# A change to a kernel

A Trainium2 kernel in raw Bass. Each change is traced through the code before it is run; then its result is given, and at the end why.

## The inputs

From the reference program:

~~~python
D_MODEL = 1024
BATCH = 1
SEQ = 256
DEPTH = 2
GRID_W = 64
CTX_LEN = 256
EPS = 1e-6
POOL_WIDTH = 512
POOL_WINDOWS = (2, 4, 8, 16)
POOL_GROUP = POOL_WIDTH // len(POOL_WINDOWS)
HY_WIDTH = 512
HY_EMB = 33
HY_BANDS = (HY_EMB - 1) // 2
HY_FILTER_HIDDEN = 64
MLA_HEADS = 8
QK_NOPE = 64
QK_ROPE = 32
QK_DIM = QK_NOPE + QK_ROPE
V_HEAD = 64
Q_LORA = 384
KV_LORA = 256
MLA_SCALE = QK_DIM ** -0.5
ROPE_BASE = 10000.0
Q_BLOCK = 128
D_FF = 4 * D_MODEL
N_BRANCH = 3
N_MOD = 6
OFF_POOL = 0
OFF_HY = OFF_POOL + POOL_WIDTH
OFF_Q = OFF_HY + 3 * HY_WIDTH
OFF_KV = OFF_Q + Q_LORA
OFF_GATE = OFF_KV + KV_LORA + QK_ROPE
D_IN = OFF_GATE + N_BRANCH * D_MODEL
kernel_name = 'hybrid_pool_hyena_mla_prefix_dit'
~~~

The reference program's inputs, by name, type and shape:

~~~text
x: float32 [1, 256, 1024]
c: float32 [1, 1024]
ctx: float32 [1, 256, 1024]
c_ctx: float32 [1024]
w_mod: float32 [2, 1024, 6144]
b_mod: float32 [2, 6144]
norm1_g: float32 [2, 1024]
norm2_g: float32 [2, 1024]
w_in: float32 [2, 1024, 5792]
pool_w: float32 [2, 4, 128, 128]
pool_scale: float32 [2, 512]
pool_out: float32 [2, 512, 1024]
hy_conv_w: float32 [2, 3, 1536]
hy_conv_b: float32 [2, 1536]
hy_f_w1: float32 [2, 33, 64]
hy_f_b1: float32 [2, 64]
hy_f_freq1: float32 [2, 64]
hy_f_w2: float32 [2, 64, 64]
hy_f_b2: float32 [2, 64]
hy_f_freq2: float32 [2, 64]
hy_f_w3: float32 [2, 64, 1024]
hy_decay: float32 [2, 2, 512]
hy_bias: float32 [2, 512]
hy_out: float32 [2, 512, 1024]
q_norm_g: float32 [2, 384]
w_uq: float32 [2, 384, 768]
kv_norm_g: float32 [2, 256]
w_ukv: float32 [2, 256, 1024]
w_o: float32 [2, 512, 1024]
w_out: float32 [2, 1024, 1024]
w_ff1: float32 [2, 1024, 4096]
w_ff2: float32 [2, 4096, 1024]
final_g: float32 [1024]
~~~

## The kernel

This version passes the check below. Parts that the changes do not touch are left out, as marked.

~~~python
import numpy as np
import concourse.bass as bass
from concourse import mybir
from contextlib import ExitStack
D = 1024
KB = D // 128
GATE_PARTS = {"c0": 0, "c1": 4, "a0": 0, "a1": 2, "a2": 5, "b0": 0, "b1": 3, "b2": 6}
B_PARTS = ((("b0",), ("b1",)), (("b0", "b1"),))
SEQ = 256
CTX = 256
T = SEQ + CTX
DEPTH = 2
EPS = 1e-6
POOL_WINDOWS = (2, 4, 8, 16)
HY = 512
HYB = HY // 128
# ... lines 17 to 31 left out
OFF_Q = OFF_HY + 3 * HY
# ... lines 33 to 50 left out
    for layer in range(DEPTH):
# ... lines 52 to 73 left out
        self.layer, self.name = layer, name
# ... lines 75 to 79 left out
        self.after = [[] for _ in range(self.mains)]
# ... lines 81 to 84 left out
    for layer, name, pattern in _phases():
# ... lines 86 to 161 left out
FILT = 4 * HY
# ... lines 163 to 168 left out
def backbone(nc, x_in, units_in, pairs_in, mod_units_in, params_in, consts_in, fwd_in, inv_in, counts_in, emb_in, f_w12_in,
             f_w3_in, decay_in, filt_scratch, out):
# ... lines 171 to 173 left out
    with ctx:
        def alloc(scope, name, shape, dt=F):
            return scope.enter_context(nc.sbuf_tensor(name, [128, *shape], dt))
# ... lines 177 to 181 left out
        def sems(name, n=DEPTH):
            return [sem(f"{name}_{i}") for i in range(n)]
# ... lines 184 to 206 left out
        def param(name, *shape):
            at, n = _COLS[name]
            v = params[:, at:at + n]
            if len(shape) == 2:
                return v.rearrange("p (a b) -> p a b", b=shape[1])
            if len(shape) == 3:
                return v.rearrange("p (a b c) -> p a b c", b=shape[1], c=shape[2])
            return v
        gains = param("gain", 4, KB, 2)
        final_g = param("final_g")
        pool_scale = param("pool_scale", DEPTH, 4)
        conv_w = param("conv_w", DEPTH, 3, 3 * HYB)
        conv_b = param("conv_b", DEPTH, 3 * HYB)
        hy_bias = param("hy_bias", DEPTH, HYB)
        q_g = param("q_g", DEPTH, QB)
        kv_g = param("kv_g", DEPTH, KVB)
        b_mod = param("b_mod", GROUPS, KB, 2)
        f_b, f_freq = param("f_b"), param("f_freq")
        neg_t, not_first, eps = param("neg_t"), param("not_first"), param("eps")
        ident, ones, rot = consts[:, 0:128], consts[:, 128:256], consts[:, 256:384]
        cos, sin = consts[:, 384:384 + SEQ], consts[:, 384 + SEQ:384 + 2 * SEQ]
        pick = consts[:, 384 + 2 * SEQ:384 + 2 * SEQ + 8]
        pick_sum = consts[:, 384 + 2 * SEQ + 8:384 + 2 * SEQ + 10]
        KBYTE = 256
        alloc(ctx, "pad", (32,))
        with ExitStack() as s:
            lat_sq = alloc(s, "lat_sq", (QB + KVB, T))
            alloc(s, "pad_a1", (6 * KBYTE,))
            cqh = alloc(s, "cqh", (QB, T), R)
            cql = alloc(s, "cql", (QB, T), R)
            rq = alloc(s, "rq", (T,))
            rkv = alloc(s, "rkv", (T,))
            ckh = alloc(s, "ckh", (KVB, T), R)
            ckl = alloc(s, "ckl", (KVB, T), R)
            ftab0 = alloc(s, "ftab0", (2, FTAB))
            alloc(s, "pad_a2", (4 * KBYTE,))
            k_pe_raw = alloc(s, "k_pe_raw", (T,))
            f_w12 = alloc(s, "f_w12", (2, DEPTH * HIDDEN))
            f_w3 = alloc(s, "f_w3", (2 * HY,))
            f_arg = alloc(s, "f_arg", (SEQ,))
            f_turn = alloc(s, "f_turn", (SEQ,))
            f_hid = f_turn
            f_hid2 = alloc(s, "f_hid2", (SEQ,))
            emb = f_hid2
            envelope = alloc(s, "envelope", (DEPTH, 2, 2 * HY))
            f_even = [alloc(s, "f_even", (2, HY)), mod_ring[:, 0, :].rearrange("p (a b) -> p a b", b=HY)]
# ... lines 253 to 258 stand in the diff
            pairs_1 = alloc(s, "pairs_1", (KB, 256))
        pair_slots = [pairs_0[:, 0, :, :], pairs_0[:, 1, :, :], pairs_1[:, :, :],
                      mod_ring[:, :, :].rearrange("p a b -> p (a b)").rearrange("p (k c) -> p k c", c=256)]
        with ExitStack() as s:
            alloc(s, "pad_n", (16 * KBYTE,))
            normed = alloc(s, "normed", (KB, T))
        with ExitStack() as s:
            alloc(s, "pad_r", (40 * KBYTE,))
            q_pe = alloc(s, "q_pe", (2, T))
            k_pe = alloc(s, "k_pe", (T,))
        with ExitStack() as s:
            sig = alloc(s, "sig", (KB, T))
            probs = alloc(s, "probs", (4, T))
            probs_t01 = alloc(s, "probs_t", (2, 4, SEQ))
            fh_of = by_layer(s, "fh", 4, (0, SHIFT))
            fl_of = by_layer(s, "fl", 4, (0, SHIFT))
            q_t = alloc(s, "q_t", (HEADS, T))
            k_t = alloc(s, "k_t", (HEADS, T))
            v_t = alloc(s, "v_t", (T // 128, HEADS * VH))
            probs_t2 = alloc(s, "probs_t2", (4, SEQ))
            probs_t = [probs_t01[:, 0, :, :], probs_t01[:, 1, :, :], probs_t2]
            roped = sq[:, :, :].rearrange("p a (b t) -> p a b t", t=SEQ)
        with ExitStack() as s:
            alloc(s, "pad_c", (16 * KBYTE,))
            y = alloc(s, "y", (KB, T))
            alloc(s, "pad_d", (16 * KBYTE + 2 * ROOM,))
            padded = alloc(s, "padded", (4, 2, SEQ + 2 * PAD))
            sums = alloc(s, "sums", (2, 2, SEQ + 2 * PAD))
            uh = alloc(s, "uh", (4, T), R)
            ul = alloc(s, "ul", (4, T), R)
            counts = alloc(s, "counts", (4, 2, SEQ))
            gated = alloc(s, "gated", (2, T))
        with ExitStack() as s:
            alloc(s, "pad_e", (32 * KBYTE,))
            z_t = alloc(s, "z_t", (T // 128, HY))
            alloc(s, "pad_f", (4 * KBYTE + 2 * ROOM,))
            spec_tmp = alloc(s, "spec_tmp", (2, HY))
            x0 = alloc(s, "x0", (HYB, T))
            z = alloc(s, "z", (HYB, T))
            spec = alloc(s, "spec", (4, HY))
            ftab = alloc(s, "ftab", (2, FTAB))
            itab = alloc(s, "itab", (4, HALF))
            filt = alloc(s, "filt", (4, HY))
            halves = alloc(s, "halves", (4, HY))
            conv_v = sq[:, 0, :]
            mixh_of, mixl_of = ([v.rearrange("p a b -> p (a b)").rearrange("p (s c t) -> p s c t", s=2, t=SEQ) for v in at]
                                for at in (fh_of, fl_of))
# ... lines 306 to 316 left out
            gap_top = alloc(s, "gap_top", (1024,))
        with ExitStack() as s:
            gap_sig = alloc(s, "gap_sig", (4, 1024))
        with ExitStack() as s:
            alloc(s, "pad_h", (64 * KBYTE + 2 * ROOM,))
            gap_relu = alloc(s, "gap_relu", (7, 1024))
        gap_slots = {"w_out": [gap_hy[:, a, :] for a in range(9)] + [gap_top[:, :]] + [gap_sig[:, a, :] for a in range(4)],
                     "ff2b": [gap_xl[:, a, :] for a in range(4)] + [gap_relu[:, a, :] for a in range(7)]}
        S_BANKS = (4, 5, 2, 3)
        KV1_BANK = 4
        IN_NORM = [PHASES[1, "kv"].g0 + j for j in range(2)]
        def latent_bank(i):
            p = PHASES[1, "q"]
            return (2 + p.dve0 % 2, 2 + (p.dve0 + 1) % 2, 6, 0, 1)[i]
        def pooled_bank(p, g):
            return 2 + (p.dve0 + g) % 2 if g < 2 else 4 + g
        neg_max, row_sum = small[:, 8:12], small[:, 12:16]
        ps = ctx.enter_context(nc.psum_tensor("ps", [128, 8, 512], F))
        params_in_s, consts_in_s, h_in_s = sem("params_loaded"), sem("consts_loaded"), sems("h_loaded", 4)
        sine_in_s, f_w3_in_s, ftab_in_s = sem("sine_inputs_loaded"), sem("f_w3_loaded"), sem("ftab_loaded")
        decay_in_s = sems("decay_loaded")
        unit_loaded = sems("unit_loaded", SLOTS)
        hi_ready, lo_ready = sem("weight_hi_ready"), sem("weight_lo_ready")
        unit_done = sem("unit_multiplied")
        part_done = sem("part_multiplied")
        act_bank_free = sem("act_bank_free")
        dve_bank_free = sem("dve_bank_free")
        pair_loaded = sems("pair_loaded", PAIR_SLOTS)
        pair_done, pair_copied, pair_turned = sem("pair_multiplied"), sem("pair_rows_copied"), sem("pair_rows_turned")
        pair_added, pair_ready = sem("pair_added"), sem("pair_ready")
        x_squared, x_full = sem("x_squared"), sem("x_full_ready")
        x_paired, idle_clear = sem("x_paired"), sem("idle_tile_clear")
        mod_loaded = sems("mod_unit_loaded", MOD_SLOTS)
        gap_loaded = sem("gap_units_loaded")
        mod_done = sem("mod_unit_multiplied")
        mod_copied = sem("mod_rows_copied")
        mod_turned = sem("mod_rows_turned")
        mod_ready = sem("mod_ready")
        silu_sig, silu_clear, silu_ready = (sem(n) for n in ("silu_sig", "silu_clear", "silu_ready"))
        h_squared, squares_added, sumsq_ready = sem("h_squared"), sem("squares_added"), sem("sumsq_ready")
        last_squared = sem("last_block_squared")
        std_ready, rstd_ready = sem("std_ready"), sem("rstd_ready")
        normed_dve, normed_pool = sem("normed_by_vector"), sem("normed_by_gpsimd")
        x_hi, x_split = sem("x_hi_ready"), sem("x_split")
        dve_step = sem("dve_step")
        pool_step = sem("pool_step")
# ... lines 363 to 369 stand in the diff
        lat_sumsq, lat_std, lat_rstd = sems("lat_sumsq"), sems("lat_std"), sems("lat_rstd")
        kpe_rotated, kpe_ready, kpe_spread = sem("kpe_rotated"), sem("kpe_ready"), sems("kpe_spread")
        q_ctx_ready = sem("q_ctx_ready")
        qpe_rotated, q_ready = sem("qpe_rotated"), sem("q_ready")
        scores_ready, max_ready, exp_done, probs_ready = (sems(n) for n in ("scores_ready", "max_ready", "exp_done", "probs_ready"))
        transposed, pt_act, pv_done, o_ready = (sems(n) for n in ("transposed", "pt_act", "pv_done", "o_ready"))
        y_added = sems("y_added")
        y_hi, y_split = sems("y_hi"), sems("y_split")
        counts_loaded, pool_mean, u_hi, u_split = (sems(n) for n in ("counts_loaded", "pool_mean", "u_hi", "u_split"))
        pads_clear, pool_hi = sem("pads_clear"), sems("pool_hi")
        tables_loaded = sem("tables_loaded")
        conv_mid, zv_ready, z_transposed, z_copied = (sems(n) for n in ("conv_mid", "zv_ready", "z_transposed", "z_copied"))
        z_spec, z_cross, spec_ready, conv_done, hy_mixed, hy_hi, hy_ready = (sems(n) for n in ("z_spec", "z_cross", "spec_ready", "conv_done", "hy_mixed", "hy_hi", "hy_ready"))
        odd_copied, halves_ready, filt_ready, spec_joined = sem("odd_copied"), sem("halves_ready"), sem("filt_ready"), sem("spec_joined")
        gain_ready = sem("final_gain_ready")
        relu2_ready, hid_hi, hid_ready = sem("relu2_ready"), sem("hid_hi"), sem("hid_ready")
        out_stored = sem("out_stored")
        def streams(layer):
            return [(0, slice(0, SEQ)), (1, slice(SEQ, T))] if layer == 0 else [(0, slice(0, SEQ))]
        def drained(layer, name, count=None):
            p = PHASES[layer, name]
            return 2 + (p.act0 if name in BY_ACT else p.dve0) + (p.results if count is None else count)
        def mod_slot(i):
            if i in GAP_SLOTS:
                layer, name, slot = GAP_SLOTS[i]
                return gap_slots[name][slot], gap_loaded, 16 * GAP_COUNTS[layer, name]
            r = RING.index(i)
            return mod_ring[:, r % MOD_SLOTS, :], mod_loaded[r % MOD_SLOTS], 16 * (r // MOD_SLOTS + 1)
        def mod_bank(v):
            return 4 + v % 2
        def vectors_ready(engine, count):
            engine.wait_ge(mod_ready, count - MOD_FIRST // KB)
        def unit_width(g):
            return UNIT_WIDTHS.get(g, 1024)
        def wait_result(engine, p, j, i):
            if i == p.per_unit - 1:
                engine.wait_ge(unit_done, p.g0 + j + 1)
            else:
                engine.wait_ge(part_done, p.part0 + j * (p.per_unit - 1) + i + 1)
        def width(layer):
            return T if layer == 0 else SEQ
        def gate_drained(layer, b, m):
            return drained(layer, f"gate_{b}0", m + 1)
        def by_stream(v):
            return v.rearrange("p (s t) -> p s t", t=SEQ)
        NORM_T = (T, T, T, SEQ, SEQ)
# ... lines 416 to 473 left out
        def _(pool):
# ... lines 475 to 479 left out
            pool.dma_start(emb[0:HY_EMB, :], emb_in).then_inc(sine_in_s, 16)
            pool.dma_start(f_w12[:, :, :], f_w12_in).then_inc(sine_in_s, 16)
            pool.dma_start(consts[:, :], consts_in).then_inc(consts_in_s, 16)
            pool.wait_ge(h_in_s[3], 16)
            pool.dma_start(f_w3[:, :], f_w3_in).then_inc(f_w3_in_s, 16)
            pool.dma_start(decay[:, :], decay_in[0:1, :].broadcast_to([128, 2 * HY])).then_inc(decay_in_s[0], 16)
            pool.wait_ge(pair_loaded[1], 16)
            pool.dma_start(ftab0[:, :, :], fwd_in).then_inc(ftab_in_s, 16)
            def squares(v, layer=None, name=None):
                n = NORM_T[v]
                for m in range(KB - 1):
                    pool.wait_ge(dve_bank_free, drained(layer, name, m + 1))
                    if m == 0:
                        pool.tensor_tensor(sq_sum[:, 0:n], h[:, 0, 0:n], h[:, 0, 0:n], ALU.mult).then_inc(squares_added, 1)
                        continue
                    pool.tensor_tensor(sq[:, m % 2, 0:n], h[:, m, 0:n], h[:, m, 0:n], ALU.mult).then_inc(h_squared, 1)
                    if m == KB - 2:
                        continue
                    pool.wait_ge(h_squared, squared_before(v) + m)
                    pool.wait_ge(squares_added, added_before(v) + m)
                    pool.tensor_tensor(sq_sum[:, 0:n], sq_sum[:, 0:n], sq[:, m % 2, 0:n], ALU.add).then_inc(squares_added, 1)
            def apply_rstd(v):
                pool.wait_ge(rstd_ready, parts_before(v + 1))
                for m in BY_POOL:
                    pool.wait_ge(gain_ready, m + 1)
                    pool.tensor_tensor(gained[:, m, :], gained[:, m, :], rstd[:, 0:SEQ], ALU.mult).then_inc(normed_pool, 1)
            def add_branch(layer, name):
                n = width(layer)
                for m in range(KB):
                    pool.wait_ge(dve_bank_free, drained(layer, name, m + 1))
                    pool.tensor_tensor(y[:, m, 0:n], y[:, m, 0:n], gated[:, m % 2, 0:n], ALU.add).then_inc(y_added[layer], 1)
            def filter_parts(f):
                for tb in range(2):
                    pool.wait_ge(f_weighted, 4 * tb + 3 + f)
                    if f:
                        pool.wait_ge(pair_done, KB)
                    e = envelope[:, f, tb, :]
                    pool.tensor_tensor(f_even[f][:, tb, :], e[:, 0:HY], e[:, HY:], ALU.add).then_inc(f_parts, 1)
                    pool.tensor_tensor(f_odd[f][:, tb, :], e[:, 0:HY], e[:, HY:], ALU.subtract).then_inc(f_parts, 1)
            def filter_abs_sum(f):
                for tb in range(2):
                    pool.wait_ge(f_abs, 2 * f + tb + 1)
                    e = envelope[:, f, tb, :]
                    chained(pool.tensor_tensor(e[:, 0:HY], e[:, 0:HY], e[:, HY:], ALU.add))
                pool.tensor_tensor(envelope[:, f, 0, 0:HY], envelope[:, f, 0, 0:HY], envelope[:, f, 1, 0:HY], ALU.add)                    .then_inc(f_summed, 1)
            pool.wait_ge(f_env, 2)
            pool.dma_start(decay[:, :], decay_in[1:2, :].broadcast_to([128, 2 * HY])).then_inc(decay_in_s[1], 16)
# ... lines 527 to 537 stand in the diff
                n = width(layer)
                ns = n // SEQ
                if ns == 2:
                    pool.wait_ge(dve_bank_free, drained(layer, "uq", 2))
                    for hd in range(HEADS):
                        pool.tensor_copy(q_t[NOPE:QK, hd, SEQ:T], q_pe[32 * (hd % 4):32 * (hd % 4) + 32, hd // 4, SEQ:T])\
                            .then_inc(q_ctx_ready, 1)
                pool.wait_ge(o_ready[layer], HEADS // 2 * ns)
                pool.dma_start(counts[:, :, :, :], counts_in).then_inc(counts_loaded[layer], 16)
                pool.memset(padded[:, :, :, 0:PAD], 0.0).then_inc(pads_clear, 1)
                pool.memset(padded[:, :, :, PAD + SEQ:], 0.0).then_inc(pads_clear, 1)
                pool.wait_ge(counts_loaded[layer], 16)
                pool.wait_ge(pads_clear, 2 * layer + 2)
                for g, w in enumerate(POOL_WINDOWS):
                    pool.wait_ge(act_bank_free, drained(layer, "pool", g + 1))
                    if g:
                        pool.wait_ge(pool_mean[layer], g)
                    src, step, length = padded[:, g, 0:ns, :], 1, SEQ + 2 * PAD
                    for b in range(g + 1):
                        length -= step
                        dst = sums[:, b % 2, 0:ns, :]
                        chained(pool.tensor_tensor(dst[:, :, 0:length], src[:, :, 0:length],
                                                   src[:, :, step:step + length], ALU.add))
                        src, step = dst, 2 * step
                    at = PAD - w // 2
                    mean = sums[:, (g + 1) % 2, 0:ns, 0:SEQ]
                    chained(pool.tensor_tensor(mean, src[:, :, at:at + SEQ], counts[:, g, 0:ns, :], ALU.mult))
                    own = padded[:, g, 0:ns, PAD:PAD + SEQ]
                    pool.tensor_tensor(own, mean, own, ALU.subtract).then_inc(pool_mean[layer], 1)
# ... lines 567 to 574 stand in the diff
                pool.wait_ge(tables_loaded, 48 * layer + 48)
                for part in range(2):
                    even, odd = halves[:, 2 * part, :], halves[:, 2 * part + 1, :]
                    pool.tensor_tensor(filt[:, 2 * part, :], even, odd, ALU.add).then_inc(filt_ready, 1)
                    pool.tensor_tensor(filt[:, 2 * part + 1, :], even, odd, ALU.subtract).then_inc(filt_ready, 1)
                add_branch(layer, "hy_out")
                squares(2 * layer + 1, layer, "w_out")
                squares(2 * layer + 2, layer, "ff2b")
                if layer == DEPTH - 1:
                    apply_rstd(2 * layer + 2)
        @block.scalar
        def _(act):
            steps = [0]
            def chained(instruction):
                steps[0] += 1
                instruction.then_inc(act_step, 1)
                act.wait_ge(act_step, steps[0])
            def split(g):
                if g >= UNITS:
                    return
                if g >= SLOTS:
                    act.wait_ge(unit_done, g - SLOTS + 1)
                act.wait_ge(unit_loaded[g % SLOTS], 16 * (g // SLOTS + 1))
                n = unit_width(g)
                act.activation(wh[:, g % SLOTS, 0:n], raw[:, g % SLOTS, 0:n], ACT.Copy).then_inc(hi_ready, 1)
            def mod_events(p, j):
                for what, v in p.after[j]:
                    if what == "copy":
                        copy_mod(v)
            def copy_mod(v):
                act.wait_ge(mod_done, KB * (v + 1) - MOD_FIRST)
                if v > MOD_FIRST // KB:
                    act.wait_ge(mod_turned, v - MOD_FIRST // KB)
                act.activation(mod_rows[:, :], ps[:, mod_bank(v), 0:MOD_COLS], ACT.Copy).then_inc(mod_copied, 1)
            def hi_copy(dst, src, wait, value, signal):
                act.wait_ge(wait, value)
                act.activation(dst, src, ACT.Copy).then_inc(signal, 1)
            def std(v):
                n = NORM_T[v]
                if v:
                    act.wait_ge(dve_bank_free, drained((v - 1) // 2, "w_out" if v % 2 else "ff2b"))
                    act.wait_ge(squares_added, added_before(v + 1))
                    act.activation(sq[:, 1, 0:n], h[:, KB - 1, 0:n], ACT.Square).then_inc(last_squared, 1)
                if v == 2 * DEPTH:
                    final_gain(KB - 1)
                act.wait_ge(sumsq_ready, v + 1)
                for t in NORM_PARTS[v]:
                    act.activation(rstd[:, t], ps[:, SUMSQ_BANK[v], t], ACT.Sqrt, bias=eps[:, 0:1], scale=1.0 / D).then_inc(std_ready, 1)
            def final_gain(m):
                act.wait_ge(dve_bank_free, drained(DEPTH - 1, "ff2b", m + 1))
                act.activation(gained[:, m, :], h[:, m, 0:SEQ], ACT.Copy, scale=final_g[:, m:m + 1]).then_inc(gain_ready, 1)
# ... lines 626 to 635 left out
            def norm_hi(v, m):
                act.wait_ge(x_full, m + 1)
                n = NORM_T[v]
                act.activation(xh_of[v // 2][:, m, 0:n], normed[:, m, 0:n], ACT.Copy).then_inc(x_hi, 1)
            def norm(v):
                std(v)
                if v == 2:
                    split(IN_NORM[0])
                shift = VECTORS * (v // 2) + 3 * (v % 2)
                for part, tokens in enumerate(NORM_PARTS[v]):
                    if part:
                        split(IN_NORM[1])
                    for m in range(KB):
                        act.wait_ge(normed_dve, KB * (parts_before(v) + part) + m + 1)
                        for s in range(tokens.start // SEQ, tokens.stop // SEQ):
                            t = slice(s * SEQ, (s + 1) * SEQ)
                            last = act.activation(xh_of[v // 2][:, m, t], normed[:, m, t], ACT.Identity, bias=mods[:, shift, m, s:s + 1])
                        last.then_inc(x_hi, 1)
            def gates(layer, b):
                p = PHASES[layer, "gate_" + b]
                n = width(layer)
                m0 = GATE_PARTS[b]
                for j in range(p.mains):
                    split(p.g0 + j + AHEAD)
                    act.wait_ge(unit_done, p.g0 + j + 1)
                    act.activation(sig[:, m0 + j, 0:n], ps[:, (p.act0 + j) % 2, 0:n], ACT.Sigmoid).then_inc(act_bank_free, 1)
                    mod_events(p, j)
            def straight(layer, name):
                p = PHASES[layer, name]
                for j in range(p.mains):
                    if p.g0 + j + AHEAD not in IN_NORM:
                        split(p.g0 + j + AHEAD)
                    yield j, p
                    mod_events(p, j)
            act.wait_ge(params_in_s, 16)
            act.activation(silu[:, :, :], param("c", KB, 2), ACT.Sigmoid).then_inc(silu_sig, 1)
            act.activation(small[:, 0:1], params[:, 0:1], ACT.Copy).then_inc(act_bank_free, 2)
            def filter_sines(stage):
                act.wait_ge(f_arg_ready, stage + 1)
                act.activation((f_hid, f_hid2)[stage][:, :], f_arg[:, :], ACT.Sin).then_inc(f_sin, 1)
            def filter_envelope(f):
                act.wait_ge(decay_in_s[f], 16)
                chained(act.activation(decay[:, :], decay[:, :], ACT.Abs))
                for tb in range(2):
                    act.activation(envelope[:, f, tb, :], decay[:, :], ACT.Exp, scale=neg_t[:, tb:tb + 1]).then_inc(f_env, 1)
            def filter_absolutes(f):
                for tb in range(2):
# ... lines 683 to 692 stand in the diff
            def copy_pair(m):
                act.wait_ge(pair_done, m + 1)
                act.activation(mod_rows[:, :], ps[:, 4 + m % 2, 0:256], ACT.Copy).then_inc(pair_copied, 1)
            def lat_square(layer, i, bank, g, nt):
                act.wait_ge(unit_done, g + 1)
                act.activation(lat_sq[:, i, 0:nt], ps[:, bank, 0:nt], ACT.Square).then_inc(lat_sq_ready[layer], 1)
            for m in range(KB):
                first_square(m)
            std(0)
            copy_pair(0)
            for g in range(2):
                split(g)
            filter_sines(0)
            for m in range(KB):
                norm_full(0, m)
                norm_hi(0, m)
                if m == 0:
                    for g in range(2, WAVE):
                        split(g)
                if m + 1 < KB:
                    copy_pair(m + 1)
                if m == 2:
                    filter_sines(1)
                elif m == 1:
                    filter_envelope(0)
                elif m == 4:
                    filter_envelope(1)
            def first_square_of(j):
                lat_square(0, j, WAVE_BANKS[j], j, T)
            split(WAVE)
            first_square_of(0)
            split(WAVE + 1)
            first_square_of(1)
            filter_copy(0, 0)
            filter_copy(0, 1)
            split(WAVE + 2)
            first_square_of(2)
            first_square_of(3)
            split(WAVE + 3)
            filter_absolutes(0)
            filter_copy(0, 2)
            filter_copy(0, 3)
            lat_square(0, 4, KV1_BANK, 4, T)
            filter_absolutes(1)
            split(2 * WAVE)
            for i in range(4):
                filter_copy(1, i)
            for layer in range(DEPTH):
# ... lines 741 to 761 left out
                for hd in range(HEADS):
                    act.activation(k_t[NOPE:QK, hd, :], k_pe[0:ROPE, :], ACT.Copy).then_inc(kpe_spread[layer], 1)
# ... lines 764 to 775 left out
                for jb, (hd, s) in enumerate(jobs):
# ... lines 777 to 781 left out
                    for half in range(2 if jobs[jb][1] == 0 else 1):
                        act.activation(probs_t[jb % 3][:, 2 * half:2 * half + 2, :],
                                       ps[:, 6 + half, :].rearrange("p (k q) -> p k q", q=SEQ), ACT.Copy).then_inc(pt_act[layer], 1)
                for _ in straight(layer, "wo"):
                    pass
                for j, p in straight(layer, "pool"):
                    act.wait_ge(unit_done, p.g0 + j + 1)
                    act.wait_ge(pads_clear, 2 * layer + 2)
                    act.activation(padded[:, j, 0:ns, PAD:PAD + SEQ],
                                   ps[:, (p.act0 + j) % 2, 0:n].rearrange("p (s t) -> p s t", t=SEQ),
                                   ACT.Copy).then_inc(act_bank_free, 1)
# ... lines 793 to 799 left out
                for j, p in straight(layer, "pool_w"):
                    for g in range(4):
                        wait_result(act, p, j, g)
                        act.activation(fh_of[layer][:, g, 0:n], ps[:, pooled_bank(p, g), 0:n], ACT.Copy, scale=pool_scale[:, layer, g:g + 1])\
# ... lines 804 to 817 left out
                for tb in range(2 * ns):
                    act.wait_ge(z_transposed[layer], tb + 1)
                    act.activation(z_t[:, tb, :], ps[:, 6 + tb % 2, :], ACT.Copy).then_inc(z_copied[layer], 1)
                for s, parts in enumerate(B_PARTS[layer]):
# ... lines 822 to 825 left out
                    for part in range(2):
                        act.wait_ge(z_spec[layer], 4 * s + 2 * part + 2)
                        act.activation(halves[:, 2 * part + 1, :], ps[:, 5 + 2 * part, :], ACT.Copy).then_inc(odd_copied, 1)
# ... lines 829 to 844 left out
                for half in "ab":
                    r0 = 16 * (2 * layer + (half == "b"))
                    def hidden_hi(i, r0=r0, n=n):
                        act.wait_ge(relu2_ready, r0 + i + 3)
                        act.activation(hid_h_of[layer][:, i, 0:n], relu2[:, i % 2, 0:n], ACT.Copy).then_inc(hid_hi, 1)
# ... lines 850 to 861 left out
        def _(dve):
# ... lines 863 to 964 left out
            def filter_weighted(i):
                tb, d = divmod(i, 2)
                dve.wait_ge(f_taps, i + 1)
                for f in range(DEPTH):
                    dve.wait_ge(f_env, 2 * f + 2)
                    e = envelope[:, f, tb, d * HY:(d + 1) * HY]
# ... lines 971 to 1005 left out
            norm_lo(0, 0)
            for g in range(1, WAVE):
                split(g)
            for m in range(KB):
                if m:
                    norm_lo(0, m)
                if m + 1 < KB:
                    add_pair(m + 1)
                if m + 2 < KB:
                    norm_by_rstd(0, m + 2)
                if m == 1:
                    filter_sine_argument(1)
                elif m >= 4:
                    filter_weighted(m - 4)
            split(WAVE)
            for layer in range(DEPTH):
                n = width(layer)
                ns = n // SEQ
                latents = [(cqh, cql, q_g, j, n) for j in range(QB)] + [(ckh, ckl, kv_g, j, T) for j in range(KVB)]
                def latent(i, bank):
                    dh, dl, g, j, nt = latents[i]
                    dve.wait_ge(lat_sq_ready[layer], i + 1)
                    hi_lo(dh[:, j, 0:nt], dl[:, j, 0:nt], ps[:, bank, 0:nt], g[:, layer, j:j + 1])
                if layer == 0:
                    for i in range(WAVE):
                        latent(i, WAVE_BANKS[i])
                        if i + 1 < WAVE:
                            split(WAVE + i + 1)
                    latent(WAVE, KV1_BANK)
                    filter_l1(0)
                    split(2 * WAVE)
                    dve.wait_ge(unit_done, PHASES[0, "kpe"].g0 + 1)
                    dve.tensor_copy(k_pe_raw[0:ROPE, :], ps[0:ROPE, 2 + PHASES[0, "kpe"].dve0 % 2, :]).then_inc(dve_bank_free, 1)
                    filter_l1(1)
                else:
                    i = 0
                    for name in ("q", "kv"):
                        for _ in straight(layer, name):
                            latent(i, latent_bank(i))
                            i += 1
                    for _, _, _, bank in straight(layer, "kpe"):
                        dve.tensor_copy(k_pe_raw[0:ROPE, :], ps[0:ROPE, bank, :]).then_inc(dve_bank_free, 1)
                dve.wait_ge(lat_std[layer], 1)
                chained(dve.reciprocal(rq[:, 0:n], rq[:, 0:n]))
                chained(dve.tensor_scalar(rq[:, 0:n], rq[:, 0:n], SCALE, None, ALU.mult))
                dve.wait_ge(lat_std[layer], 3)
                dve.reciprocal(rkv[:, :], rkv[:, :]).then_inc(lat_rstd[layer], 1)
# ... lines 1053 to 1060 stand in the diff
                chained(dve.tensor_tensor(roped[0:ROPE, 1, 0, :], ps[0:ROPE, 6, 0:SEQ], sin[0:ROPE, :], ALU.mult))
                dve.tensor_tensor(k_pe[0:ROPE, 0:SEQ], roped[0:ROPE, 0, 0, :], roped[0:ROPE, 1, 0, :], ALU.add)\
                   .then_inc(kpe_ready, 1)
                dve.wait_ge(lat_rstd[layer], 2)
                for j, i, _, bank in straight(layer, "uq"):
                    b = 2 * j + i
                    if b >= 2:
                        for half in range(2):
                            rows = slice(64 * half, 64 * half + 64)
                            last = dve.tensor_tensor(q_t[0:NOPE, 2 * (b - 2) + half, 0:n], ps[rows, bank, 0:n], rq[rows, 0:n], ALU.mult)
                        last.then_inc(dve_bank_free, 1)
                    else:
                        dve.tensor_tensor(q_pe[:, b, 0:n], ps[:, bank, 0:n], rq[:, 0:n], ALU.mult).then_inc(dve_bank_free, 1)
                for j, i, _, bank in straight(layer, "ukv"):
                    if j == 0:
                        for half in range(2):
                            rows = slice(64 * half, 64 * half + 64)
                            last = dve.tensor_tensor(k_t[0:NOPE, 2 * i + half, :], ps[rows, bank, :], rkv[rows, :], ALU.mult)
                    else:
                        last = dve.tensor_scalar(v_t[:, i, :], ps[:, bank, :], small[:, 4 + i:5 + i], None, ALU.mult)
                    last.then_inc(dve_bank_free, 1)
                dve.wait_ge(qpe_rotated, layer + 1)
                dve.wait_ge(dve_bank_free, drained(layer, "uq"))
                for b in range(2):
                    dve.tensor_tensor(roped[:, 0, b, :], q_pe[:, b, 0:SEQ], cos[:, :], ALU.mult)
                    chained(dve.tensor_tensor(roped[:, 1, b, :], ps[:, 6, b * SEQ:(b + 1) * SEQ], sin[:, :], ALU.mult))
                    for i in range(4):
                        rows = slice(32 * i, 32 * i + 32)
                        done = dve.tensor_tensor(q_t[NOPE:QK, 4 * b + i, 0:SEQ], roped[rows, 0, b, :], roped[rows, 1, b, :], ALU.add)
                        if (b, i) == (1, 3):
                            done.then_inc(q_ready, 1)
                        else:
                            chained(done)
                loop(layer, "gate_c1")
                jobs = [(hd, s) for s in range(ns) for hd in range(HEADS)]
                def maxima(jb):
                    keys = T if jobs[jb][1] == 0 else CTX
                    for qb in range(2):
                        dve.wait_ge(scores_ready[layer], 2 * jb + qb + 1)
                        c = 2 * (jb % 2) + qb
                        dve.tensor_reduce(neg_max[:, c:c + 1], ps[:, S_BANKS[c], 0:keys], AX.X, ALU.max, negate=True)\
                           .then_inc(max_ready[layer], 1)
                def normalise(jb):
                    keys = T if jobs[jb][1] == 0 else CTX
                    both = row_sum[:, 2 * (jb % 2):2 * (jb % 2) + 2]
                    dve.wait_ge(exp_done[layer], 2 * jb + 2)
                    chained(dve.reciprocal(both, both))
# ... lines 1108 to 1307 left out
        def _(pe):
# ... lines 1309 to 1376 left out
                    main(p, j)
                    mod_events(p, j)
            def straight(layer, name):
                p = PHASES[layer, name]
                for j in range(p.mains):
                    pe.wait_ge(lo_ready, p.g0 + j + 1)
                    yield j, p, (p.g0 + j) % SLOTS
                    mod_events(p, j)
            def act_bank(p, i):
                pe.wait_ge(act_bank_free, p.act0 + i + 1)
                return (p.act0 + i) % 2
            def dve_bank(p, i):
                pe.wait_ge(dve_bank_free, p.dve0 + i + 1)
                return 2 + (p.dve0 + i) % 2
            def rms(v):
                n = NORM_T[v]
                pe.wait_ge(squares_added, added_before(v + 1))
                pe.matmul(ps[:, SUMSQ_BANK[v], 0:n], ones, sq_sum[:, 0:n], start=True, stop=False)
                pe.wait_ge(h_squared, squared_before(v + 1))
                pe.matmul(ps[:, SUMSQ_BANK[v], 0:n], ones, sq[:, 0, 0:n], start=False, stop=False)
                pe.wait_ge(last_squared, v)
                pe.matmul(ps[:, SUMSQ_BANK[v], 0:n], ones, sq[:, 1, 0:n], start=False, stop=True).then_inc(sumsq_ready, 1)
            def gates(layer, b):
                n = width(layer)
                def main(p, j):
                    bank = act_bank(p, j)
                    blocks(ps[:, bank, 0:n], (p.g0 + j) % SLOTS, xh_of[layer], xl_of[layer], n).then_inc(unit_done, 1)
                loop(layer, "gate_" + b, main)
            def warm(count):
                for _ in range(count):
                    pe.matmul(ps[:, 0, :], sq_sum[:, 0:128], sq_sum[:, :], start=True, stop=True)
            pe.wait_ge(idle_clear, 1)
            warm(5)
            pe.wait_ge(sine_in_s, 32)
            pe.matmul(ps[:, 7, 0:SEQ], f_w12[0:HY_EMB, 0, :], emb[0:HY_EMB, :], start=True, stop=True).then_inc(f_pre, 1)
            def filter_taps(i):
                tb, d = divmod(i, 2)
                if i:
                    pe.wait_ge(f_weighted, 2 * i)
                for f in range(DEPTH):
                    rows = slice(f * HIDDEN, (f + 1) * HIDDEN)
                    mm = pe.matmul(ps[:, 7 - f, :], f_hid2[rows, tb * 128:(tb + 1) * 128],
                                   f_w3[rows, d * HY:(d + 1) * HY], start=True, stop=True)
                mm.then_inc(f_taps, 1)
            def filter_spectrum(f, i):
                part, parity = (f_even, f_odd)[i // 2][f], i % 2
# ... lines 1423 to 1429 stand in the diff
            def filter_l1(f):
                pe.wait_ge(f_summed, f + 1)
                if f:
                    pe.wait_ge(f_l1_ready, 2 * f)
                for c in range(HYB):
                    mm = pe.matmul(ps[:, 5, 64 + HYB * f + c:65 + HYB * f + c], envelope[:, f, 0, c * 128:(c + 1) * 128], ones[:, 0:1],
                                   start=True, stop=True)
                mm.then_inc(f_l1, 1)
            pe.wait_ge(act_bank_free, 2)
            pe.wait_ge(dve_bank_free, 2)
            pe.wait_ge(consts_in_s, 16)
            warm(2)
            for c in range(4):
                pe.wait_ge(x_paired, c + 1)
                mm = pe.matmul(ps[:, SUMSQ_BANK[0], :], ones, normed[:, 2 * c, :], start=c == 0, stop=c == 3)
            mm.then_inc(sumsq_ready, 1)
            pe.wait_ge(silu_ready, 1)
            pair(0)
            turn_pair(0)
            pair(1)
            warm(3)
            pe.wait_ge(f_sin, 1)
            pe.matmul(ps[:, 7, 0:SEQ], f_w12[:, 1, :], f_hid[:, :], start=True, stop=True).then_inc(f_pre, 1)
            first = [(g, WAVE_BANKS[g]) for g in range(WAVE)]
            for m in range(KB):
                if m + 1 < KB:
                    turn_pair(m + 1)
                wave_step(0, m, first[:2], T, (x_split, 0))
                if m + 2 < KB:
                    pair(m + 2)
                wave_step(0, m, first[2:], T, (x_split, 0))
                if m == 3:
                    pe.wait_ge(f_w3_in_s, 16)
                    pe.wait_ge(f_sin, 2)
                if 3 <= m < 7:
                    filter_taps(m - 3)
            def first_kv():
                p = PHASES[0, "kv"]
                pe.wait_ge(lo_ready, p.g0 + 2)
                pe.wait_ge(pair_added, KB)
                blocks(ps[:, KV1_BANK, :], (p.g0 + 1) % SLOTS, xh_of[0], xl_of[0], T).then_inc(unit_done, 1)
            def key_pe(layer):
                for j, p, slot in straight(layer, "kpe"):
                    bank = 2 + p.dve0 % 2
                    if layer:
                        pe.wait_ge(dve_bank_free, drained(layer, "q", 2))
# ... lines 1476 to 1493 left out
            pe.wait_ge(f_copied, 4 * DEPTH)
# ... lines 1495 to 1706 left out
def _units(w):
# ... lines 1708 to 1714 left out
    for (layer, name), p in PHASES.items():
# ... lines 1716 to 1744 left out
        elif name == "hy":
            x0, x1, v = (columns(OFF_HY + i * HY, HY) for i in range(3))
# ... lines 1747 to 1762 left out
def _params(w):
# ... lines 1764 to 1768 left out
    def thirds(v):
        return np.concatenate([v[..., HY:2 * HY], v[..., 2 * HY:], v[..., :HY]], axis=-1)
# ... lines 1771 to 1809 left out
    both = np.concatenate([np.cos(turn), -np.sin(turn)], axis=1)
# ... lines 1811 to 1822 left out
def kernel(**inputs):
# ... lines 1824 to 1833 left out
    arrays = {
# ... lines 1835 to 1841 left out
        "f_w3": w["hy_f_w3"].reshape(DEPTH * HIDDEN, 2 * HY),
        "decay": w["hy_decay"].reshape(DEPTH, 2 * HY),
# ... lines 1844 to 1852 left out
~~~

## The check

Each version is built for the chip and then run in the instruction-level simulator with its race detector on. The run must end, and the outputs must be finite and agree with the reference within bounds. A version can fail by a data race, a semaphore race, a deadlock, NaN or inf, wrong values, a read of memory that it has not written, or a refusal by the build. The simulator fills memory that was never written with NaN and refuses most reads of bytes that still belong to an earlier tile.

## Change 1, to the kernel above

~~~diff
--- before.py
+++ after.py
@@ -253,6 +253,9 @@
             f_odd = [alloc(s, "f_odd", (2, HY)), mod_ring[:, 1, :].rearrange("p (a b) -> p a b", b=HY)]
             filt0 = alloc(s, "filt0", (FILT,))
             decay = alloc(s, "decay", (2 * HY,))
+            filt_top = alloc(s, "filt_top", (HY,))
+            filt_out = [[filt0[:, i * HY:(i + 1) * HY] for i in range(4)],
+                        [decay[:, 0:HY], decay[:, HY:], filt_top[:, :], f_w3[:, 0:HY]]]
         with ExitStack() as s:
             pairs_0 = alloc(s, "pairs_0", (2, KB, 256))
             alloc(s, "pad_p", (16 * KBYTE,))
@@ -363,7 +366,7 @@
         act_step = sem("act_step")
         f_pre, f_arg_ready, f_sin = sem("f_pre"), sem("f_arg_ready"), sem("f_sin")
         f_env, f_parts, f_abs, f_summed = (sem(n) for n in ("f_env", "f_parts", "f_abs", "f_summed"))
-        f_saved = [sems("f_saved_0", 4), sems("f_saved_1", 1) * 4]
+        f_saved = sems("f_saved")
         f_taps, f_weighted, f_l1, f_l1_ready = sem("f_taps"), sem("f_weighted"), sem("f_l1"), sem("f_l1_ready")
         f_spec, f_copied = sem("f_spec"), sem("f_copied")
         lat_sq_ready = sems("lat_sq_ready")
@@ -527,11 +530,11 @@
             def filter_save(f):
                 for i in range(4):
                     pool.wait_ge(f_copied, 4 * f + i + 1)
-                    pool.dma_start(filt_scratch[f, :, i * HY:(i + 1) * HY], filt0[:, i * HY:(i + 1) * HY]).then_inc(f_saved[f][i], 16)
+                    pool.dma_start(filt_scratch[f, :, i * HY:(i + 1) * HY], filt_out[f][i]).then_inc(f_saved[f], 16)
             filter_parts(0)
             filter_abs_sum(0)
+            filter_parts(1)
             filter_save(0)
-            filter_parts(1)
             filter_abs_sum(1)
             filter_save(1)
             for layer in range(DEPTH):
@@ -567,8 +570,7 @@
                 add_branch(layer, "pool_out")
                 pool.wait_ge(dve_bank_free, drained(layer, "pool_w"))
                 pool.wait_ge(y_added[layer], KB)
-                for i in range(4):
-                    pool.wait_ge(f_saved[layer][i], 64 if layer else 16)
+                pool.wait_ge(f_saved[layer], 64)
                 pool.dma_start(ftab[:, :, :], fwd_in).then_inc(tables_loaded, 16)
                 pool.dma_start(itab[:, :, :], inv_in).then_inc(tables_loaded, 16)
                 pool.dma_start(halves[:, :, :].rearrange("p a b -> p (a b)"), filt_scratch[layer]).then_inc(tables_loaded, 16)
@@ -683,10 +685,8 @@
                     act.wait_ge(f_parts, 4 * f + 2 * tb + 2)
                     act.activation(envelope[:, f, tb, :], envelope[:, f, tb, :], ACT.Abs).then_inc(f_abs, 1)
             def filter_copy(f, i):
-                if f:
-                    act.wait_ge(f_saved[0][i], 16)
                 act.wait_ge(f_spec, 4 * f + i + 1)
-                act.activation(filt0[:, i * HY:(i + 1) * HY], ps[:, 7 - i % 2, :], ACT.Copy).then_inc(f_copied, 1)
+                act.activation(filt_out[f][i], ps[:, 7 - i % 2, :], ACT.Copy).then_inc(f_copied, 1)
             def first_square(m):
                 act.wait_ge(h_in_s[m // 2], 16)
                 act.activation(normed[:, m, :], h[:, m, :], ACT.Square).then_inc(x_squared, 1)
@@ -1053,8 +1053,8 @@
                 dve.reciprocal(small[:, 4:8], small[:, 4:8]).then_inc(lat_rstd[layer], 1)
                 loop(layer, "gate_c0")
                 if layer == 0:
-                    for i in range(4):
-                        dve.wait_ge(f_saved[DEPTH - 1][i], 64)
+                    for f in range(DEPTH):
+                        dve.wait_ge(f_saved[f], 64)
                 dve.wait_ge(kpe_rotated, layer + 1)
                 dve.tensor_copy(k_pe[0:ROPE, SEQ:T], k_pe_raw[0:ROPE, SEQ:T])
                 dve.tensor_tensor(roped[0:ROPE, 0, 0, :], k_pe_raw[0:ROPE, 0:SEQ], cos[0:ROPE, :], ALU.mult)
@@ -1423,7 +1423,7 @@
                 o = 4 * f + i
                 if i == 0:
                     pe.wait_ge(f_parts, 4 * f + 4)
-                if i >= 2:
+                if o >= 2:
                     pe.wait_ge(f_copied, o - 1)
                 pe.matmul(ps[:, 7 - i % 2, :], ftab0[:, parity, i // 2 * HALF:(i // 2 + 1) * HALF], part[:, parity, :],
                           start=True, stop=True).then_inc(f_spec, 1)
~~~

### Trace

1. The hunks, in order.
 - Allocation: adds `filt_top` (HY words) after `decay`. `filt_out[0]` is four slices of `filt0`; `filt_out[1]` is the two halves of `decay`, `filt_top`, and `f_w3[:, 0:HY]`.
 - Semaphores: `f_saved` becomes two semaphores, one per filter, instead of five.
 - Pool: `filter_save` reads `filt_out[f][i]`, and `filter_parts(1)` moves ahead of `filter_save(0)`.
 - Pool table load: one wait `f_saved[layer], 64`.
 - Scalar `filter_copy`: drops the wait on `f_saved[0][i]` and writes `filt_out[f][i]`.
 - Vector: waits for both `f_saved` at 64 in layer 0.
 - Tensor `filter_spectrum`: the `f_copied` wait applies from `o >= 2`.

2. Layout, in KiB from the start of the overlaid scopes and taking 4-byte elements. `lat_sq` 0-10, pad 10-16, `cqh` 16-22, `cql` 22-28, `rq`, `rkv` 28-32, `ckh`, `ckl` 32-40. `ftab0` is 2 KiB if HALF is 128, so 40-42; pad 42-46, `k_pe_raw` 46-48, `f_w12` 48-49, `f_w3` 49-53, `f_arg`, `f_turn`, `f_hid2` 53-56. `envelope` 56-72, `f_even` 72-76, `f_odd` 76-80, `filt0` 80-88, `decay` 88-92, `filt_top` 92-94. Another scope reaches `probs_t2` at about 92 plus 2*ROOM, and `halves` ends near the same place. The total with the base allocations cannot be formed; growth is at most 2 KiB. The residents behind lines 306 to 316 are not shown.

3. Can the copies for filter 1 overwrite `decay` while it is needed? The second decay DMA follows `pool.wait_ge(f_env, 2)`, and Scalar reads it after `decay_in_s[1]` in `filter_envelope(1)`, called at m == 4. `filter_copy(1, 0)` is later on the same Scalar queue, which the Trainium skill's PSUM page gives as strict FIFO. The Abs write is chained, the Exp outputs pass through `f_env` 4, `f_weighted`, `f_parts` 8, and `filter_absolutes(1)` waits for that 8 before the copies. So the Exp reads have ended.

4. Is `f_w3` still needed when `filter_copy(1, 3)` writes its first 512 columns? Its readers are the `filter_taps` matmuls, issued at m = 3 to 6. The copy waits `f_spec` 8, incremented by a later matmul that itself needed `f_parts` 8. That needed `f_weighted` 8, which needs `f_taps` 4. The last tap has therefore completed by semaphore, and its DMA load was waited for earlier by Tensor.

5. Bank reuse, now that Scalar and Pool are less coupled. Previously `filter_parts(1)` followed `filter_save(0)`, so `f_parts` 8 implied `f_copied` 4. That implication is gone. With banks `7 - i % 2`: o=4 writes bank 7, last read by copy o=2, and waits `f_copied` 3; o=5 writes bank 6, last read by copy 3, and waits 4; o=6 waits 5; o=7 waits 6. The guard `if o >= 2` exactly replaces the lost order. For o=0 and 1 nothing changed; any wait ahead of those calls lies in lines 1476 to 1493.

6. Moved `filter_parts(1)`: are its inputs ready and its outputs free? It waits `f_weighted` 4 and 8. Weighted increments run i=0 to 3 with f=0, 1, so the fourth is (i=1, f=1) and the eighth (i=3, f=1), which match tb=0 and tb=1. It writes `f_even[1]`, `f_odd[1]` inside `mod_ring`, also pair slot 3; `pool.wait_ge(pair_done, KB)` remains. Refilling of `mod_ring` by the loading queue lies in lines left out, and the event it must follow, reading by the spectrum matmuls, has not changed.

7. Could the new order deadlock? Pool runs parts(0), abs_sum(0), parts(1), save(0), abs_sum(1), save(1). parts(1) needs only Tensor pairs and Vector weights, both finished in the first wave loop (pair(7) is issued at m=5, taps(3) at m=6). save(0) needs `f_copied` 1 to 4; Scalar supplies these, its `filter_absolutes(0)` needing only `f_parts` 4. Scalar's `filter_absolutes(1)` needs `f_parts` 8, which no longer waits for save(0). Tensor's added waits of 3 and 4 were implied before by `f_parts` 8. abs_sum(1), hence `f_summed` 2, comes after save(0) just as it did. No edge closes a new cycle.

8. Removing the Scalar wait on `f_saved[0][i]`: it protected `filt0` from being rewritten by filter 1 while the DMA read it. Filter 1 now writes four other places, so the protection has no bytes left to guard. save(f) waits `f_copied` 4f+i+1, so each DMA reads bytes already copied.

9. Semaphore totals: four DMAs of 16 on `f_saved[f]` reach 64 only when all have landed. The DMA page of the Trainium skill warns that intermediate values with several DMAs in flight prove nothing; here both waiters take the full 64, so the warning does not bite. Pool's `halves` load of `filt_scratch[layer]` follows that.

10. Who next writes the newly long-lived bytes? `q_t` starts at 48 plus 2*ROOM and covers `f_w3`. Vector writes it after the two `f_saved` waits, in its program, and Pool's context copy waits `drained(0, "uq", 2)`, which comes from that Vector code. `k_t` and `v_t` cover `envelope` to `filt0`; Vector's writes come after the waits. Scalar's `k_t[NOPE:QK]` reads `k_pe`, which is written after the waits; its own wait line is left out. `probs_t2` over `decay` and possibly `filt_top` needs scores, hence `q_t`. Before the waits Vector writes `k_pe_raw` at 46-48, `rq`, `rkv` and the latents, all below `f_w3`; Scalar's gate c0 writes `sig` at 0-16. `padded`, `counts` and `halves` come after `o_ready` or later.

11. Legality: Scalar reads PSUM and writes SBUF [128, 512] as before; Pool's DMA reads SBUF only. `f_w3` and `decay` are both defined before `filt_out`. Each source slice has the width of its scratch slice.

12. Weighing: no printed line gives a fault. The riskiest new access is spectrum matmul o=4 into bank 7 while copy o=2 may read it, closed by `if o >= 2: pe.wait_ge(f_copied, o - 1)`. Remaining doubt lies in what the unseen layout keeps at 92-94 KiB early on, and in total space. The forecast is a pass.

Verdict before the run: it passes the check (chance of passing: 87 in 100).

### Result

The version passed the check. It also gave the right result on a Trainium2 chip.

## Why change 1 passed

A near version failed with a data race:

~~~text
PsumBankConflict: PSUM bank conflict (core 0): PE WRITE(ps) and the earlier Activation READ(ps) both use PSUM bank 7, partitions 0-31, and nothing orders them: the earlier instruction is Activation instruction #68 and engine PE is only synchronized with Activation instructions through #67.
Prior Instruction I-1255 : ACT Activation wait:S[f_spec]>=3 out=[dt.float32@filt0_set+1024:[[2048, 128], [1, 512]]] in=[dt.float32@ps_set+3584:[[4096, 128], [1, 512]], 0, 1, 0] func=ActivationFunctionType.Copy  update:S[f_copied]++1
[cut]
~~~

From that version to this one:

~~~diff
--- before.py
+++ after.py
@@ -1424,5 +1424,5 @@
                 if i == 0:
                     pe.wait_ge(f_parts, 4 * f + 4)
-                if i >= 2:
+                if o >= 2:
                     pe.wait_ge(f_copied, o - 1)
                 pe.matmul(ps[:, 7 - i % 2, :], ftab0[:, parity, i // 2 * HALF:(i // 2 + 1) * HALF], part[:, parity, :],
~~~

The easiest place to break was reuse of PSUM bank 7 when the spectrum of filter 1 begins. In the kernel before the change `filter_parts(1)` followed `filter_save(0)`, which waits for `f_copied` 4. The wait `f_parts` 8 ahead of the fifth matmul (o = 4, bank `7 - 0`) therefore also ordered it after all four copies of filter 0.

Moving `filter_parts(1)` ahead of `filter_save(0)` drops that order, since `f_parts` 8 now implies only `f_copied` 2, through the `f_abs` 2 that `filter_abs_sum(0)` waits for. The line that restores it is `if o >= 2: pe.wait_ge(f_copied, o - 1)`: o = 4 waits for 3 and o = 5 for 4, exactly the last readers of banks 7 and 6.

The near version kept `if i >= 2`, so o = 4 (i = 0) waited only for `f_parts`. Its message names I-1255, which waits `S[f_spec]>=3`, reads PSUM offset 3584 (bank 7) and writes `filt0` at 1024: that is `filter_copy(0, 2)`. PE is ordered only through Activation instruction #67, one short. The message does not print the PE instruction; it is likely the o = 4 matmul. The rule, that two engines on one bank and quadrant need an ordering wait, is in the Trainium skill's PSUM page and in the message.

The trace in hindsight. The forecast was right. Step 5 decided it: it saw that `f_parts` 8 no longer carries `f_copied` 4, recounted the waits as 3, 4, 5 and 6, and named the guard. The near version's conflict on bank 7 is the pair named there.

No step that the forecast rests on proves false. Step 10 slips where it says that `k_t` and `v_t` cover `envelope` to `filt0`: by its own start for `q_t`, the 16 KiB of `q_t` cover the first part of `envelope`. This is harmless, since `q_t` too is written only after the `f_saved` waits. The result settles the doubts left open on space and on what sits at 92 to 94 KiB in this build. Step 2 rested on an assumed HALF of 128 and on an unseen layout. Step 6 left the refill of `mod_ring`, and step 10 the Scalar wait before the `k_t` copies, to lines not printed.

To carry over. When a block is moved earlier on one engine, list the orders that its increments carried for other engines, and check that each one still needed is kept in another way, as here by a direct wait, especially where PSUM banks rotate across an outer loop and the guard tests only the inner index.
